# A change to a kernel

A Trainium2 kernel in raw Bass. Each change is traced through the code before it is run; then its result is given, and at the end why.

## The inputs

From the reference program:

~~~python
D_MODEL = 1024
BATCH = 1
SEQ = 1024
DEPTH = 1
DEC_BATCH = 8
DEC_SEQ = 8
PAST_LEN = 2048
PAGE_SIZE = 128
HEAD_DIM = 64
A_WIDTH = D_MODEL // 2
N_HEADS_A = A_WIDTH // HEAD_DIM
IDX_HEADS = 4
IDX_DIM = 64
IDX_SCALE = (IDX_HEADS * IDX_DIM) ** -0.5
ATT_SCALE = HEAD_DIM ** -0.5
TOPK_MAX = 256
Q_BLOCK = 128
REL_BUCKETS = 32
REL_MAX_DIST = 128
HEAD_B = 64
B_WIDTH = D_MODEL // 2
N_HEADS_B = B_WIDTH // HEAD_B
D_DECAY = 64
D_AAA = 64
D_GATE = 128
GN_EPS = 64e-5
D_FF = 4 * D_MODEL
RMS_EPS = 1e-6
RWKV_SPLIT = (B_WIDTH, D_DECAY, B_WIDTH, B_WIDTH, D_AAA, D_GATE)
RWKV_COLS = 3 * B_WIDTH + D_DECAY + D_AAA + D_GATE
RWKV_OFF = 3 * A_WIDTH + IDX_HEADS * IDX_DIM + IDX_DIM + IDX_HEADS
SPLIT_SIZES = (A_WIDTH, A_WIDTH, A_WIDTH, IDX_HEADS * IDX_DIM, IDX_DIM, IDX_HEADS, RWKV_COLS, D_MODEL, D_MODEL)
N_COLS = RWKV_OFF + RWKV_COLS + 2 * D_MODEL
kernel_name = 'hybrid_dsa_rwkv7_gated_step'
~~~

The reference program's inputs, by name, type and shape:

~~~text
x_prompt: float32 [1, 1024, 1024]
x_sample: float32 [8, 8, 1024]
cache_k: float32 [160, 128, 8, 64]
cache_v: float32 [160, 128, 8, 64]
cache_idx_k: float32 [160, 128, 64]
state_wkv: float32 [8, 8, 64, 64]
state_shift: float32 [8, 1024]
page_table: int32 [8, 16]
rel_bias: float32 [32, 8]
norm_mix: float32 [1024]
w_in: float32 [1024, 5700]
rwkv_mu: float32 [1792]
rwkv_w0: float32 [512]
rwkv_w2: float32 [64, 512]
rwkv_a0: float32 [512]
rwkv_a2: float32 [64, 512]
rwkv_g2: float32 [128, 512]
rwkv_k_k: float32 [512]
rwkv_k_a: float32 [512]
rwkv_r_k: float32 [8, 64]
rwkv_ln_w: float32 [512]
rwkv_ln_b: float32 [512]
w_branch_a: float32 [512, 1024]
w_branch_b: float32 [512, 1024]
w_out: float32 [1024, 1024]
norm_mlp: float32 [1024]
w_mlp_in: float32 [1024, 4096]
w_mlp_out: float32 [4096, 1024]
norm_final: float32 [1024]
~~~

## The kernel

This version passes the check below. Parts that the changes do not touch are left out, as marked.

~~~python
import itertools
from contextlib import ExitStack
import concourse.bass as bass
import numpy as np
from concourse import mybir
F32 = mybir.dt.float32
BF16 = mybir.dt.bfloat16
I32 = mybir.dt.int32
ALU = mybir.AluOpType
ACT = mybir.ActivationFunctionType
AX = mybir.AxisListType
ds = bass.ds
D = 1024
KO = D // 128
TP = 1024
NB, ST = 8, 8
TS = NB * ST
NT = TP + TS
NTX = NT + NB
PAST, PAGE = 2048, 128
NPG = PAST // PAGE
HA, DH = 8, 64
HP = HA // 2
# ... lines 24 to 28 left out
W_RW = 1860
W_R, W_WD, W_RK, W_RV, W_AD, W_GD = (W_RW + o for o in (0, 512, 576, 1088, 1600, 1664))
W_GA, W_GB = 3652, 4676
B_QI, B_KI, B_R, B_RK, B_RV, B_LO, B_GD, B_Q, B_K, B_V, NBLK = 0, 2, 3, 7, 11, 15, 16, 17, 21, 25, 29
# ... lines 33 to 43 left out
    def sb(self, name, shape, dt=F32, stack=None):
        return (stack or self.stack).enter_context(self.nc.sbuf_tensor(self._name(name), shape, dt))
    def ps(self, name, shape, stack):
        return stack.enter_context(self.nc.psum_tensor(self._name(name), shape, F32))
    def sem(self, name):
        self.sems.append(self.counts.enter_context(self.nc.semaphore(self._name(name))))
        return self.sems[-1]
# ... lines 51 to 56 left out
                def _(sp):
                    for s in self.sems:
                        sp.sem_clear(s)
    def dram(self, name, shape, dt=F32):
        return self.nc.dram_tensor(name, shape, dt, kind="Internal").ap()
class Chain:
    def __init__(self, eng, sem):
        self.eng, self.sem, self.n, self.seen = eng, sem, 0, 0
    def mark(self, ins):
        self.n += 1
        ins.then_inc(self.sem, 1)
# ... lines 68 to 71 left out
    def done(self, ins):
        self.mark(ins)
        self.wait()
# ... lines 75 to 86 left out
        def _(pool):
            nc.gpsimd.memset(p.ident[:, :], 0.0).then_inc(s, 1)
            nc.gpsimd.memset(p.halves[:, :], 0.0).then_inc(s, 1)
            nc.gpsimd.memset(p.ones[:, :], 1.0).then_inc(s, 1)
            pool.wait_ge(s, 3)
            nc.gpsimd.affine_select(out=p.ident[:, :], in_=p.ident[:, :], compare_op=ALU.not_equal, fill=1.0,
                                    base=0, pattern=[[-1, 128]], channel_multiplier=1).then_inc(s, 1)
            pool.wait_ge(s, 4)
            nc.gpsimd.memset(p.halves[0:64, 0:64], 1.0).then_inc(s, 1)
            pool.wait_ge(s, 5)
            nc.gpsimd.memset(p.halves[64:128, 64:128], 1.0).then_inc(s, 1)
            pool.wait_ge(s, 6)
def settle(p, eng, name):
    eng.sem_inc(p.settled[name])
def load_x(nc, p, x_prompt, x_sample, state_shift):
# ... lines 102 to 105 left out
    turned, kept = p.sem("x_turned"), p.sem("xT_kept")
# ... lines 107 to 109 left out
    xs = x_sample.rearrange("b t d -> (b t) d")
    with own, nc.Block() as block:
# ... lines 112 to 147 left out
        def evacuate(eng, copy, half):
            def one(n, b, rows):
                eng.wait_ge(turned, n + 1)
                src = ps[:, b, half, :].rearrange("p (k t) -> p k t", k=4)[:, :, 0:rows]
# ... lines 152 to 157 left out
        def _(act):
            evacuate(act, nc.scalar.copy, 0)
        @block.vector
        def _(dve):
            evacuate(dve, nc.vector.tensor_copy, 1)
def norm_t(nc, p, x, gain, out=None):
# ... lines 164 to 170 left out
    g_in, squared, summed, rooted, chain = (p.sem(n) for n in ("gain_in", "squared", "summed", "rooted", "norm_chain"))
    with own, nc.Block() as block:
        @block.sync
        def _(sp):
            with nc.allow_non_contiguous_dma(reason="one gain per channel"):
                sp.dma_start(g[:, :], gain.rearrange("(k p) -> p k", p=128)).then_inc(g_in, 16)
        @block.gpsimd
        def _(pool):
            nc.gpsimd.memset(eps[:, :], 1e-6).then_inc(g_in, 1)
# ... lines 180 to 194 left out
        def _(pe):
            n = 0
            for c, (t0, w) in enumerate(CH):
                for k in range(KO):
                    pe.wait_ge(squared, n + 1)
                    nc.tensor.matmul(ps[:, c, 0:w], p.ones[:, :], sq[:, n % 4, 0:w], start=(k == 0),
                                     stop=(k == KO - 1)).then_inc(summed, 1)
                    n += 1
        @block.vector
        def _(dve):
            chain_ = Chain(dve, chain)
            dve.wait_ge(g_in, 17)
            for c, (t0, w) in enumerate(CH):
                dve.wait_ge(rooted, c + 1)
                chain_.done(nc.vector.reciprocal(rs[:, c, 0:w], rs[:, c, 0:w]))
                for k in range(KO):
                    chain_.mark(nc.vector.scalar_tensor_tensor(
                        out=out[:, k, t0:t0 + w], in0=x[:, k, t0:t0 + w], scalar=g[:, k:k + 1],
                        in1=rs[:, c, 0:w], op0=ALU.mult, op1=ALU.mult))
            chain_.wait()
NI = TP // 128
SEARCHED = [i for i in range(NI) if (i + 1) * 128 > TOPK]
S_OFF = {i: sum((j + 1) * 128 for j in SEARCHED if j < i) for i in SEARCHED}
S_ALL = sum((i + 1) * 128 for i in SEARCHED)
M_OFF = [sum((j + 1) * 128 for j in range(i)) for i in range(NI + 1)]
NKS = PAST + TS
def causal_masks(nc, p, stack):
# ... lines 222 to 224 left out
    with nc.Block() as block:
        @block.gpsimd
        def _(pool):
# ... lines 228 to 233 left out
            nc.gpsimd.affine_select(out=v, in_=v, compare_op=ALU.is_ge, fill=NEG, base=0,
                                    pattern=[[-ST, NB], [-1, ST]], channel_multiplier=1).then_inc(s, 1)
            pool.wait_ge(s, 4)
            nc.gpsimd.affine_select(out=v, in_=v, compare_op=ALU.is_ge, fill=NEG, base=ST - 1,
# ... lines 238 to 244 stand in the diff
    SLOTS, RING = 4, 4
    w = sb("w_pr", [128, SLOTS, KO * 128])
    stage = sb("stage_pr", [128, 2, NTX])
    qi, kw = sb("qi", [128, 2, NTX]), sb("kw", [68, NTX])
    ki = sb("ki", [128, NT])
    rel = sb("relu_dots", [128, RING, 512])
    pt = sb("page_ids", [1, NB * NPG], I32)
    pages = sb("idx_pages", [128, NB, NPG * 64])
    kt = sb("idx_keys_T", [128, 2, TP])
    qw = sb("qi_and_weights", [128, 2 * IH, TS])
# ... lines 255 to 278 stand in the diff
    page_in = [[p.sem(f"ps_page_in{b}_{by}") for by in ("sp", "act")] for b in range(NB)]
# ... lines 280 to 288 stand in the diff
    NU = len(units)
    tiles = [(j, 128, p.sc[:, S_OFF[i]:S_OFF[i] + (i + 1) * 128]) for j, i in enumerate(SEARCHED)]
# ... lines 291 to 297 stand in the diff
            .then_inc(page_in[b][by], 16)
    with own, nc.Block() as block:
        @block.sync
        def _(sp):
            def weights():
                for n, (parts, _, _) in enumerate(blocks):
# ... lines 304 to 306 left out
                    for c0, src in parts:
                        dst = w[:, n % SLOTS, :].rearrange("p (k c) -> p k c", k=KO)[:, :, c0:c0 + src.shape[1]]
                        sp.dma_start(dst, src.rearrange("(k p) c -> p k c", p=128)).then_inc(w_ready[n % SLOTS], 16)
            def key_pages():
                yield 0.0
                sp.wait_ge(S["pt_in"], 16)
                for n, (b, g) in enumerate((b, g) for b in range(NB) for g in BY_SP):
                    yield 1.1 * n
                    load_page(sp, b, g, 0)
            def once():
                yield -2.0
                sp.dma_start(pt[:, :], page_table.rearrange("b (o g) -> o (b g)", o=1)).then_inc(S["pt_in"], 16)
# ... lines 319 to 324 stand in the diff
                sp.dma_start(shift_sample, last[1:1 + NB, :]).then_inc(S["last_out"], 16)
                yield 18.0
                sp.wait_ge(S["kw_stored"], 16)
                for e in range(2):
                    sp.dma_start(ki[64 * e:64 * e + 64, :], p.proj[B_KI, 0:64, 0:NT]).then_inc(S["ki_in"], 16)
# ... lines 330 to 335 left out
                sp.dma_start(p.bias_d.rearrange("h p m -> p h m"), eb[:, :, :]).then_inc(S["nb_kept"], 16)
                yield NEW + 1.0
                sp.wait_ge(S["q_stored"], 32)
                for h in range(IH):
                    for e in range(2):
                        src = p.proj[B_QI + h // 2, 64 * (h % 2):64 * (h % 2) + 64, TP:NT]
# ... lines 342 to 347 stand in the diff
            sp.wait_ge(S["s_mask"], 1)
            for h in range(2):
                sp.dma_start(p.msk_d[:, h * ST:h * ST + ST, :], msk[:, :]).then_inc(S["m_kept"], 16)
            sp.wait_ge(S["m_kept"], 32)
            sp.wait_ge(S["h_kept"], 16)
# ... lines 353 to 358 stand in the diff
            def project():
                loads = [0] * SLOTS
                for n, (parts, width, _) in enumerate(blocks):
                    loads[n % SLOTS] += len(parts)
                    wk = w[:, n % SLOTS, :].rearrange("p (k c) -> p k c", k=KO)
                    for c, (t0, m) in enumerate(CHX):
                        q = 3 * n + c
                        for half in range(2):
# ... lines 367 to 369 left out
                            if half == 0 and q >= 2:
                                pe.wait_ge(S["kept"], q - 1)
# ... lines 372 to 416 left out
            def turn_pages(b, half):
# ... lines 418 to 422 left out
                else:
                    pe.wait_ge(S["kt_made"], 2 * b + half - 1)
# ... lines 425 to 428 left out
            def dots_past(b):
                s = b % 2
                pe.wait_ge(S["kt_made"], 2 * b + 2)
                pe.wait_ge(S["staged"], b + 1)
                if b >= 2:
                    pe.wait_ge(S["weighed"], 2 * b - 2)
                for g in range(NPG):
                    r0 = 64 * (g % 2)
                    o = s * 256 + (g // 2) * 32
                    ins = MM(B[:, 2 + g % 2, o:o + 32], kt[r0:r0 + 64, s, (g // 2) * 128:(g // 2) * 128 + 128],
# ... lines 439 to 452 stand in the diff
                        pe.wait_ge(S["scores_kept"], q - 1)
# ... lines 454 to 457 left out
            weave(project(), bias(), turn_last(), turn_kw(), dots_new(), past())
        @block.scalar
# ... lines 460 to 466 stand in the diff
                        act.wait_ge(S["made"], q + 1)
                        if n == 0:
# ... lines 469 to 479 stand in the diff
            def keep_last():
                yield 10.5
                act.wait_ge(S["last_turned"], 1)
                nc.scalar.copy(last[:, :], B[0:1 + NB, 2:4, :].rearrange("p a c -> p (a c)")).then_inc(S["last_kept"], 1)
            def key_pages():
                yield 0.0
                act.wait_ge(S["pt_in"], 16)
                for n, (b, g) in enumerate((b, g) for b in range(NB) for g in BY_ACT):
                    yield 1.2 * n
                    load_page(act, b, g, 1)
            def relu():
# ... lines 491 to 496 stand in the diff
                    nc.scalar.activation(rel[0:m, u % RING, 0:n], B[0:m, u % RING, 0:n], ACT.Relu).then_inc(S["relued"], 1)
# ... lines 498 to 511 stand in the diff
            ch = Chain(dve, S["chain"])
            ch.mark(V.memset(cnt[:, :], 0.0))
            ch.mark(V.memset(zeros[:, :], 0.0))
            ch.mark(V.memset(p.lo[TS:128, nj - 1:nj], 0.0))
            ch.done(V.memset(p.hi[TS:128, nj - 1:nj], 0.0))
            V.memset(eb[:, :, NE:NW], 0.0).then_inc(S["nb_sub"], 1)
# ... lines 518 to 524 left out
            for g in range(3):
# ... lines 526 to 528 left out
                src = B[0:r, g % 2, 0:a * 128].rearrange("p (a c) -> p a c", a=a)[:, :, 0:68]
                V.tensor_copy(kn[0:r, 4 * g:4 * g + a, :], src).then_inc(S["kw_rows"], 1)
# ... lines 531 to 570 left out
                V.tensor_copy(p.ss[0:TS, q * 512:q * 512 + 512], B[0:TS, 4 + q % 2, :]).then_inc(S["scores_kept"], 1)
# ... lines 572 to 597 left out
            for i in range(NI):
                if i not in SEARCHED:
# ... lines 600 to 606 stand in the diff
                ch.mark(nc.vector.scalar_tensor_tensor(out=t, in0=x, scalar=p.lo[0:m, j:j + 1], in1=a,
                                                       op0=ALU.is_gt, op1=ALU.subtract))
# ... lines 609 to 614 left out
                out = msk[:, :] if i is None else p.mask[:, M_OFF[i]:M_OFF[i + 1]]
                ins = nc.vector.tensor_scalar(out, a, 1.0, -NEG, ALU.subtract, ALU.mult)
                if i is None:
                    ins.then_inc(S["s_mask"], 1)
                else:
                    ch.done(ins)
RD = -float(np.exp(-0.5))
VECS = ("w0", "a0", "k_k", "k_a", "r_k", "ln_w", "ln_b", "mu_r", "mu_k", "mu_v")
CK = 64
NC = TP // CK
LV = 5
def rwkv_constants():
# ... lines 627 to 634 left out
    half = lambda m: np.concatenate([m[0:64, 0:64], m[0:64, 0:64]], 0)
# ... lines 636 to 651 left out
def rwkv(nc, p, a, wkv_prompt, wkv_sample, const_d):
    own = ExitStack()
    w_in = a["w_in"]
    def sb(name, shape, dt=F32):
        return p.sb(name, shape, dt, stack=own)
    _, at = rwkv_constants()
    cst = sb("rwkv_const", [128, max(e for _, e in at.values())])
    def const(n):
# ... lines 660 to 669 stand in the diff
    lw, av, c, c2 = (sb(n, [128, NT]) for n in ("log_decay", "a_rate", "cum", "cum_before"))
    e1, e2, e3 = c, c2, lw
    kk, nrm, kn = (sb(n, [128, NT]) for n in ("kk", "kk_norm", "k_new"))
    bon, y = sb("bonus", [128, NT]), dif[2]
# ... lines 674 to 704 left out
    GB, TB, AVB, WXB, EB, SB, YB = 0, 1, 2, 3, 4, 6, 7
# ... lines 706 to 708 left out
    ROUND = {
# ... lines 710 to 716 left out
        "s_kept": NC - 1, "y1_made": 2, "y1_kept": 2, "so_made": 1, "so_kept": 1,
# ... lines 718 to 724 stand in the diff
    HS = [slice(64 * h, 64 * h + 64) for h in range(2)]
    Q = [slice(32 * q, 32 * q + 32) for q in range(4)]
    CROSS = ((0, 0), (1, 1), (0, 1), (1, 0))
    def mix_parts(x, d):
        xs_, ds_ = x[:, TP:NT].rearrange("p (b t) -> p b t", b=NB), d[:, TP:NT].rearrange("p (b t) -> p b t", b=NB)
        return [(d[:, 1:TP], x[:, 0:TP - 1], x[:, 1:TP]), (ds_[:, :, 1:ST], xs_[:, :, 0:ST - 1], xs_[:, :, 1:ST]),
                (ds_[:, :, 0], x[:, NT:NTX], xs_[:, :, 0])]
    def state(c_):
        return nf[:, 0, :] if c_ == 1 else st[:, c_, :]
# ... lines 734 to 754 stand in the diff
                    sp.wait_ge(S["bon_done"], i * 3)
                    sp.wait_ge(S["turned"], i * NI)
                    sp.wait_ge(S["s_turned"], i)
                for dst, blk, n in ((raw[1], B_RK, "raw_k"), (raw[0], B_R, "raw_r"), (raw[2], B_RV, "raw_v")):
                    sp.dma_start(dst[:, :], p.proj[blk + i]).then_inc(S[n], 16)
            def load_states(i):
                if i:
                    sp.wait_ge(S["out_s"], i * 32)
                for h in range(2):
# ... lines 764 to 769 stand in the diff
                    load_raw(i + 1)
# ... lines 771 to 785 left out
        def _(pool):
            ch = Chain(pool, S["pool"])
            ch.done(nc.gpsimd.memset(eps_gn[:, :], 64e-5))
            ch.done(nc.gpsimd.memset(xw[:, :, :], 0.0))
            for i in range(HP):
                if i:
                    pool.wait_ge(S["round_made"], i)
                for x_, d, n in ((raw[0], dif[0], "raw_r"), (raw[2], dif[2], "raw_v")):
                    pool.wait_ge(S[n], i * 16 + 16)
                    for o, i0, i1 in mix_parts(x_, d):
                        nc.gpsimd.tensor_tensor(o, i0, i1, ALU.subtract).then_inc(S["pool_dif"], 1)
                    nc.gpsimd.tensor_scalar(d[:, 0:1], x_[:, 0:1], -1.0, None, ALU.mult).then_inc(S["pool_dif"], 1)
        @block.tensor
        def _(pe):
            MM = nc.tensor.matmul
            steps = iter([(n, k) for n in range(NU) for k in range(KO)])
            def gate(count):
                for n, k in itertools.islice(steps, count):
                    w = CH[n // (2 * KO)][1]
                    if k == 0:
                        pe.wait_ge(gate_w[n % 2], 16 * (n // 2) + 16)
                        if n % (2 * KO) == 0:
                            pe.wait_ge(S["h_in"], 16 * (n // (2 * KO)) + 16)
                        if n:
                            pe.wait_ge(S["gate_kept"], n)
                    ins = MM(B[:, GB, 0:w], gw[:, n % 2, k, :], hc[:, k, 0:w], start=(k == 0), stop=(k == KO - 1))
                    if k == KO - 1:
                        ins.then_inc(S["gate_made"], 1)
            def prelude(i):
# ... lines 815 to 831 left out
                gate(16)
                pe.wait_ge(S["act_sa"], i * 6 + 6)
                pe.wait_ge(S["rk_made"], i + 1)
# ... lines 835 to 841 stand in the diff
                for t in (2 * g, 2 * g + 1):
# ... lines 843 to 1041 left out
            def normalise(i):
# ... lines 1043 to 1053 left out
                        .then_inc(S["gn_var"], 1)
                for c_, (t0, w) in enumerate(CH):
# ... lines 1056 to 1065 stand in the diff
                for g in range(4):
                    products(i, g)
                for l in range(LV):
                    for L in range(2):
                        level_p(i, L, l)
                    if l < 2:
# ... lines 1072 to 1083 stand in the diff
                    last_x(i, L)
# ... lines 1085 to 1102 left out
                for step in range(4, 9):
# ... lines 1104 to 1107 left out
                    if step < 8:
                        gate(2)
                normalise(i)
# ... lines 1111 to 1120 stand in the diff
                act.dma_start(gw[:, n % 2, :, :], w_in[:, col:col + 128].rearrange("(k p) c -> p k c", p=128))\
                    .then_inc(gate_w[n % 2], 16)
            def load_h(c_):
                t0, w = CH[c_]
                act.dma_start(hc[:, :, 0:w], p.h_d[:, :, t0:t0 + w].rearrange("k p t -> p k t")).then_inc(S["h_in"], 16)
            def keep_gate(n):
                c_, m = divmod(n, 2 * KO)
                t0, w = CH[c_]
                act.wait_ge(S["gate_made"], n + 1)
# ... lines 1130 to 1133 left out
                nc.scalar.activation(gr[:, n % 2, 0:w], B[:, GB, 0:w], ACT.Sigmoid).then_inc(S["gate_kept"], 1)
# ... lines 1135 to 1138 left out
            def prelude(i):
# ... lines 1140 to 1157 left out
                keep_gate(12 * i + 1)
                act.wait_ge(S["c_ready"], i + 1)
                nc.scalar.activation(f[:, :], fa[:, :], ACT.Exp).then_inc(S["act_exp"], 1)
                nc.scalar.activation(e2[:, :], c2[:, :], ACT.Exp).then_inc(S["act_exp"], 1)
# ... lines 1162 to 1168 stand in the diff
                if t >= 4:
# ... lines 1170 to 1176 left out
            def keep_values(i, g):
                act.wait_ge(S["av_made"], i * 4 + g + 1)
                src = B[:, AVB, (g % 2) * 256:(g % 2) * 256 + 256].rearrange("p (j c) -> p j c", j=4)
                nc.scalar.copy(wa[:, g % 2, :, 0:64], src).then_inc(S["av_kept"], 1)
# ... lines 1181 to 1200 left out
            def keep_y(i, g):
                act.wait_ge(S["rp_kept"], i * 4 + g + 1)
                dst = y[:, g * 256:g * 256 + 256].rearrange("p (t e c) -> p e t c", t=2, e=2)
                src = B[:, EB:EB + 2, 384:512].rearrange("p e (t c) -> p e t c", t=2)
                nc.scalar.copy(dst, src).then_inc(S["y0_kept"], 1)
# ... lines 1206 to 1209 left out
            for i in range(HP):
# ... lines 1211 to 1220 stand in the diff
                    assemble(i, L)
# ... lines 1222 to 1242 left out
                nc.scalar.copy(y[:, TP:NT], B[:, 5, 0:TS]).then_inc(S["s_yk"], 1)
# ... lines 1244 to 1256 left out
            keep_gate(NU - 1)
            for b in range(2):
                act.wait_ge(gate_out[b], 16 * (NU // 2))
        @block.vector
# ... lines 1261 to 1267 stand in the diff
                ch.done(V.tensor_scalar(d[:, 0:1], x[:, 0:1], -1.0, None, ALU.mult))
                return V.scalar_tensor_tensor(out=x[:, 0:NT], in0=d[:, :], scalar=mu, in1=x[:, 0:NT], op0=ALU.mult,
                                              op1=ALU.add)
            def prelude(i):
# ... lines 1272 to 1276 left out
                ch.mark(V.scalar_tensor_tensor(out=r, in0=dif[0][:, :], scalar=vs[:, 7:8], in1=r, op0=ALU.mult,
                                               op1=ALU.add))
                ch.mark(V.scalar_tensor_tensor(out=v, in0=dif[2][:, :], scalar=vs[:, 9:10], in1=v, op0=ALU.mult,
# ... lines 1280 to 1285 stand in the diff
                ch.done(V.tensor_tensor(cp, cp, mm[:, :].rearrange("p (t o) -> p t o", o=1)
                                        .to_broadcast([128, NC, CK]), ALU.subtract))
                ch.mark(V.tensor_tensor(fa[:, 0:NC - 1], cp[:, 0:NC - 1, CK - 1], mm[:, 1:NC], ALU.add))
                ch.mark(V.tensor_copy(fa[:, NC - 1:NC], c[:, TP - 1:TP]))
                ch.mark(V.tensor_copy(fa[:, NC:NC + NB], c[:, TP + ST - 1:NT:ST]))
                ch.done(V.tensor_tensor(c2[:, :], c[:, :], lw[:, :], ALU.subtract))
                dve.sem_inc(S["c_ready"])
# ... lines 1293 to 1377 left out
            def sample(i, step):
# ... lines 1379 to 1427 left out
                elif step == 7:
# ... lines 1429 to 1435 left out
                    V.tensor_tensor(y[:, TP:NT], y[:, TP:NT], B[:, 4, 0:TS], ALU.add).then_inc(S["s_ya"], 1)
            def normalise(i):
# ... lines 1438 to 1450 left out
                for c_, (t0, w) in enumerate(CH):
# ... lines 1452 to 1464 stand in the diff
                    keep_products(i, g)
# ... lines 1466 to 1488 left out
BUCKETS, MAX_DIST = 32, 128
NE, NW = 383, 384
SCALE = DH ** -0.5
def bucket_one_hot():
# ... lines 1493 to 1496 left out
    one = (np.arange(BUCKETS)[:, None] == b[None, :]).astype(np.float32)
    return np.ascontiguousarray(one[:, ::-1])
def weave(*streams):
    ahead = [[next(s), n, s] for n, s in enumerate(streams)]
    while ahead:
        first = min(ahead)
        try:
            first[0] = next(first[2])
        except StopIteration:
            ahead.remove(first)
# ... lines 1507 to 1509 left out
def attention(nc, p, k_prompt, v_prompt, k_sample, v_sample, cache_k, cache_v, page_table):
    own = ExitStack()
    def sb(name, shape, dt=F32):
        return p.sb(name, shape, dt, stack=own)
# ... lines 1514 to 1537 left out
    T = p.ps("turn_ps", [128, 512], own)
# ... lines 1539 to 1542 left out
    OS, BK = M[:, 0:128], M[:, 128:256]
# ... lines 1544 to 1547 left out
    number = {t: n for n, t in enumerate(turns)}
# ... lines 1549 to 1554 left out
    S = {n: p.sem("at_" + n) for n in names}
    k_in = [p.sem(f"at_k_in{j}") for j in range(2)]
    v_in = [p.sem(f"at_v_in{j}") for j in range(NQ)]
    HS = [slice(64 * h, 64 * h + 64) for h in range(2)]
# ... lines 1559 to 1870 left out
            def keep_keys():
                for J in range(NB * NQ):
                    b, j = divmod(J, NQ)
                    for c in (1, 3):
                        yield b + 0.2 * j + 0.05 * c + 0.001
                        act.wait_ge(S["k_turned"], J * HP + c + 1)
                        if J >= 2:
                            act.wait_ge(S["scored"], J - 1)
                        nc.scalar.copy(ktb[:, J % 2, c, :], KT[:, 1, :]).then_inc(S["kt_act"], 1)
# ... lines 1880 to 1940 left out
                V.tensor_scalar(ng[:, s:s + 1], mx[:, h, 0:1], last, -1.0, ALU.max, ALU.mult).then_inc(S["kept"], 1)
# ... lines 1942 to 1973 left out
            def keep_keys():
                for J in range(NB * NQ):
                    b, j = divmod(J, NQ)
                    for c in (0, 2):
                        yield b + 0.2 * j + 0.05 * c + 0.001
                        dve.wait_ge(S["k_turned"], J * HP + c + 1)
                        if J >= 2:
                            dve.wait_ge(S["scored"], J - 1)
                        V.tensor_copy(ktb[:, J % 2, c, :], KT[:, 0, :]).then_inc(S["kt_dve"], 1)
# ... lines 1983 to 2041 left out
                        V.tensor_copy(p.att_t[HS[h], :, TP + b * ST:TP + b * ST + ST], src).then_inc(S["done"], 1)
# ... lines 2043 to 2045 left out
class Halves:
    SLOTS, SUMS = 3, 2
# ... lines 2048 to 2057 left out
        self.w_in = [p.sem(f"w_in_{tag}{s}") for s in range(self.SLOTS)]
        self.made, self.by_act, self.by_dve = (p.sem(f"{n}_{tag}") for n in ("made", "kept_act", "kept_dve"))
        self.summed = p.sem("summed_" + tag)
        self.chain = p.sem("chain_" + tag)
# ... lines 2062 to 2066 left out
        keep = self.kinds[u] == "keep"
# ... lines 2068 to 2084 left out
        V = self.nc.vector
# ... lines 2086 to 2091 left out
    def multiply(self, pe, u, right, before=None):
# ... lines 2093 to 2119 left out
        top, low = rows
# ... lines 2121 to 2138 left out
def merge_and_mlp(nc, p, x1, w_a, w_b, w_out, gain, w_1, w_2):
    own = ExitStack()
    H2, R, LO, HI = KO // 2, FF // D, slice(0, 544), slice(544, 1088)
    A, BR, OUT, ML = 0, H2, 2 * H2, 3 * H2
# ... lines 2143 to 2148 left out
    rw_t, gate = hm[:, 0:HP, :], hm[:, HP:KO, :]
# ... lines 2150 to 2165 left out
    gate_in = [p.sem(f"mm_gate_in{n}") for n in range(2)]
    with own, nc.Block() as block:
# ... lines 2168 to 2197 left out
        def _(pool):
            nc.gpsimd.memset(eps[:, :], 1e-6).then_inc(eps_set, 1)
            nc.gpsimd.memset(rs[:, :], 0.0).then_inc(eps_set, 1)
# ... lines 2201 to 2277 left out
        def _(dve):
# ... lines 2279 to 2331 left out
            for j in range(H2):
                u, top, low = OUT + j, hm[:, j, :], hm[:, j + H2, :]
# ... lines 2334 to 2353 left out
            for r in range(R):
                for j in range(H2):
                    u = ML + r * KO + j
                    top, low = rows = (hid[:, j, :], hid[:, j + H2, :])
# ... lines 2358 to 2385 left out
def norm_rows_out(nc, p, x, gain, y_prompt, y_sample):
# ... lines 2387 to 2393 left out
    gain_in, eps_set, turned, squared, rooted, chain, kept = (
# ... lines 2395 to 2400 left out
    with own, nc.Block() as block:
        @block.gpsimd
        def _(pool):
            nc.gpsimd.memset(eps[:, :], 1e-6).then_inc(eps_set, 1)
        @block.tensor
        def _(pe):
            for n in range(N):
                if n >= 4:
                    pe.wait_ge(kept, n - 3)
                for k in range(KO):
                    ins = nc.tensor.transpose(ps[0:W[n], n % 4, k * 128:k * 128 + 128],
                                              x[:, k, n * 128:n * 128 + W[n]], p.ident[:, :])
                ins.then_inc(turned, 1)
# ... lines 2414 to 2428 left out
        def _(dve):
            ch = Chain(dve, chain)
            dve.wait_ge(gain_in, 16)
            for n in range(N):
                dve.wait_ge(rooted, n + 1)
                ch.done(nc.vector.reciprocal(rv[0:W[n], n:n + 1], rt[0:W[n], n:n + 1]))
                if n >= 4:
                    dve.wait_ge(out[n % 4], 16 * (n // 4))
                nc.vector.scalar_tensor_tensor(out=rows[0:W[n], n % 4, :], in0=ps[0:W[n], n % 4, :],
                                               scalar=rv[0:W[n], n:n + 1], in1=gain_rows[0:W[n], :], op0=ALU.mult,
                                               op1=ALU.mult).then_inc(kept, 1)
        @block.sync
        def _(sp):
            sp.dma_start(gain_rows[:, :], bass.AP(gain.tensor, 0, [[0, 128], [1, D]])).then_inc(gain_in, 16)
            for n in range(N):
                sp.wait_ge(kept, n + 1)
                dst = yp[n * 128:n * 128 + 128, :] if n < NI else ys
                sp.dma_start(dst, rows[0:W[n], n % 4, :]).then_inc(out[n % 4], 16)
            for s in range(4):
                sp.wait_ge(out[s], 16 * len(range(s, N, 4)))
def hybrid_step(nc, a, o, const_d, one_hot):
    stack = ExitStack()
    p = Prog(nc, stack)
    p.proj = p.dram("proj_T", (NBLK, 128, NTX))
# ... lines 2453 to 2457 left out
    p.msk_d = p.dram("mask_of_sample", (NB, 2 * ST, NKS), BF16)
# ... lines 2459 to 2464 stand in the diff
            p.sc = p.sb("scores", [128, S_ALL], stack=first)
            p.ss = p.sb("scores_sample", [TS, NKS], stack=first)
            p.lo = p.sb("lower_end", [128, len(SEARCHED) + 1], stack=first)
            p.hi = p.sb("upper_end", [128, len(SEARCHED) + 1], stack=first)
            p.stage(causal_masks, first)
# ... lines 2470 to 2476 stand in the diff
            p.near = p.sb("near", [128, HA, 256], stack=seen)
            p.near_k = p.sb("near_of_sample", [128, 128 + ST], stack=seen)
            p.stage(attention, o["k_prompt"], o["v_prompt"], o["k_sample"], o["v_sample"], a["cache_k"], a["cache_v"],
                    a["page_table"])
# ... lines 2481 to 2511 left out
~~~

## The check

Each version is built for the chip and then run in the instruction-level simulator with its race detector on. The run must end, and the outputs must be finite and agree with the reference within bounds. A version can fail by a data race, a semaphore race, a deadlock, NaN or inf, wrong values, a read of memory that it has not written, or a refusal by the build. The simulator fills memory that was never written with NaN and refuses most reads of bytes that still belong to an earlier tile.

## Change 1, to the kernel above

~~~diff
--- before.py
+++ after.py
@@ -238,7 +238,7 @@
                                     pattern=[[ST, NB], [0, ST]], channel_multiplier=-1).then_inc(s, 1)
             pool.wait_ge(s, 5)
 def project_score_select(nc, p, w_in, rel_bias, one_hot, idxk_prompt, idxk_sample, cache_idx_k, page_table, shift_prompt,
-                         shift_sample):
+                         shift_sample, a):
     own = ExitStack()
     def sb(name, shape, dt=F32):
         return p.sb(name, shape, dt, stack=own)
@@ -255,24 +255,25 @@
     qws = sb("qi_and_weights_of_batch", [128, 2, 2 * IH * ST])
     wd = sb("weighed_dots", [128, 2, NPG * IH * ST])
     sct = sb("scores_T", [128, NPG, TS])
-    last = sb("last_rows", [1 + NB, D])
+    last = rel.rearrange("p a c -> p (a c)")[0:1 + NB, 0:D]
+    low, gd, mul = sb("lora_in", [128, NTX]), sb("gate_in", [128, NTX]), sb("mu_lora", [128, 2])
     nj = len(SEARCHED) + 1
     mid, cnt = sb("mid", [128, nj]), sb("count", [128, nj])
     up, down = sb("is_lower_end", [128, nj], I32), sb("is_upper_end", [128, nj], I32)
-    above = sb("above", [128, NKS])
     flat = pages.rearrange("p b c -> p (b c)")
-    ties, rank = flat[:, 0:NKS], flat[:, NKS:2 * NKS]
+    above, ties, rank = (flat[:, n * NKS:n * NKS + NKS] for n in range(3))
     zeros = sb("zeros", [128, 1])
     msk = sb("sample_mask", [TS, NKS], BF16)
     oh, rb = sb("one_hot", [BUCKETS, NE]), sb("rel_bias_sb", [BUCKETS, HA])
     rbb = sb("rel_bias_wide", [BUCKETS, HA, 128])
     eb = sb("bias_by_distance", [128, HA, NW])
+    dif = eb.rearrange("p h m -> p (h m)")[:, 0:NT]
     B = p.ps("first_banks", [128, 8, 512], own)
     kn = p.kw_rows
     names = ("made", "kept", "kw_stored", "q_stored", "ki_in", "qw_in", "pt_in", "last_turned", "last_kept", "last_out",
              "h_kept", "nb_in", "nb_wide", "nb_made", "nb_sub", "nb_kept", "kw_turned", "kw_rows", "idxk_out", "dotted",
              "relued", "added", "pages_turned", "kt_made", "staged", "past_dotted", "weighed", "summed", "backed",
-             "scores_kept", "chain", "s_mask", "m_kept")
+             "scores_kept", "chain", "s_mask", "m_kept", "vec_in", "pool", "mixed", "bent", "lora_kept")
     S = {n: p.sem("ps_" + n) for n in names}
     w_ready = [p.sem(f"ps_w_in{s}") for s in range(SLOTS)]
     stored = [p.sem(f"ps_stored{s}") for s in range(2)]
@@ -280,9 +281,9 @@
     def col(c, n=128):
         return [(0, w_in[:, c:c + n])]
     blocks = [(col(W_KI, 68), 68, B_KI)] + [(col(W_QI + 128 * j), 128, B_QI + j) for j in range(2)]
+    blocks += [([(0, w_in[:, W_WD:W_WD + 64]), (64, w_in[:, W_AD:W_AD + 64])], 128, B_LO), (col(W_GD), 128, B_GD)]
     for c, b in ((W_R, B_R), (W_RK, B_RK), (W_RV, B_RV), (W_Q, B_Q), (W_K, B_K), (W_V, B_V)):
         blocks += [(col(c + 128 * j), 128, b + j) for j in range(4)]
-    blocks += [(col(W_GD), 128, B_GD), ([(0, w_in[:, W_WD:W_WD + 64]), (64, w_in[:, W_AD:W_AD + 64])], 128, B_LO)]
     NBK = len(blocks)
     units = [(i, h, c, min(512, (i + 1) * 128 - c)) for i in SEARCHED for h in range(IH)
              for c in range(0, (i + 1) * 128, 512)] + [(NI, h, 0, TS) for h in range(IH)]
@@ -291,7 +292,7 @@
     tiles.append((nj - 1, TS, p.ss[0:TS, :]))
     BY_ACT = [g for g in range(NPG) if g % 3 == 2]
     BY_SP = [g for g in range(NPG) if g % 3 != 2]
-    CHUNK, NEW, ITEM, PASTS, BATCH = 4.9, 46.0, 0.75, 84.0, 5.0
+    CHUNK, NEW, ITEM, PASTS, BATCH = 4.9, 46.0, 0.5, 68.0, 1.3
     def load_page(eng, b, g, by):
         page = eng.value_load(pt[0:1, b * NPG + g:b * NPG + g + 1], min_val=0, max_val=cache_idx_k.shape[0] - 1)
         eng.dma_start(pages[:, b, g * 64:g * 64 + 64], cache_idx_k[ds(page, 1), :, :].rearrange("a p d -> (a p) d"))\
@@ -319,6 +320,11 @@
                 yield -0.5
                 sp.dma_start(oh[:, :], one_hot).then_inc(S["nb_in"], 16)
                 sp.dma_start(rb[:, :], rel_bias).then_inc(S["nb_in"], 16)
+                mu = a["rwkv_mu"]
+                with nc.allow_non_contiguous_dma(reason="one number per channel"):
+                    sp.dma_start(mul[0:64, 0:1], mu[512:576].rearrange("(p o) -> p o", o=1)).then_inc(S["vec_in"], 16)
+                    sp.dma_start(mul[64:128, 0:1], mu[1600:1664].rearrange("(p o) -> p o", o=1)).then_inc(S["vec_in"], 16)
+                    sp.dma_start(mul[:, 1:2], mu[1664:1792].rearrange("(p o) -> p o", o=1)).then_inc(S["vec_in"], 16)
                 yield 12.0
                 sp.wait_ge(S["last_kept"], 1)
                 sp.dma_start(shift_prompt, last[0:1, :]).then_inc(S["last_out"], 16)
@@ -342,6 +348,13 @@
                         sp.dma_start(qw[64 * e:64 * e + 64, h, :], src).then_inc(S["qw_in"], 16)
                     src = p.proj[B_KI, 64 + h:65 + h, TP:NT].to_broadcast([128, TS])
                     sp.dma_start(qw[:, IH + h, :], src).then_inc(S["qw_in"], 16)
+                yield PASTS + 1.0
+                mu = a["rwkv_mu"]
+                with nc.allow_non_contiguous_dma(reason="one number per channel"):
+                    for n, src in enumerate((a["rwkv_w0"], a["rwkv_a0"], a["rwkv_k_k"], a["rwkv_k_a"],
+                                             a["rwkv_r_k"].rearrange("h d -> (h d)"), a["rwkv_ln_w"], a["rwkv_ln_b"],
+                                             mu[0:512], mu[576:1088], mu[1088:1600])):
+                        sp.dma_start(p.vec[:, :, n], src.rearrange("(c p) -> p c", p=128)).then_inc(S["vec_in"], 16)
                 yield PASTS + NB * BATCH + 20.0
                 sp.dma_start(p.h_d.rearrange("k p t -> p k t"), p.hT[:, :, 0:NT]).then_inc(S["h_kept"], 16)
             weave(once(), weights(), key_pages())
@@ -353,6 +366,24 @@
             sp.wait_ge(S["nb_kept"], 16)
             sp.wait_ge(S["idxk_out"], 32)
             sp.wait_ge(S["last_out"], 32)
+        @block.gpsimd
+        def _(pool):
+            G = nc.gpsimd
+            ch = Chain(pool, S["pool"])
+            pool.wait_ge(S["vec_in"], 16 * 3)
+            pool.wait_ge(S["nb_kept"], 16)
+            for n, x in enumerate((low, gd)):
+                pool.wait_ge(S["kept"], 3 * (4 + n))
+                xs, ds_ = (t[:, TP:NT].rearrange("p (b t) -> p b t", b=NB) for t in (x, dif))
+                ch.mark(G.tensor_tensor(dif[:, 1:TP], x[:, 0:TP - 1], x[:, 1:TP], ALU.subtract))
+                ch.mark(G.tensor_tensor(ds_[:, :, 1:ST], xs[:, :, 0:ST - 1], xs[:, :, 1:ST], ALU.subtract))
+                ch.mark(G.tensor_tensor(ds_[:, :, 0], x[:, NT:NTX], xs[:, :, 0], ALU.subtract))
+                ch.done(G.tensor_scalar(dif[:, 0:1], x[:, 0:1], -1.0, None, ALU.mult))
+                ch.done(G.tensor_scalar(dif[:, :], dif[:, :], mul[:, n:n + 1], None, ALU.mult))
+                G.tensor_tensor(x[:, 0:NT], x[:, 0:NT], dif[:, :], ALU.add).then_inc(S["mixed"], 1)
+                pool.wait_ge(S["mixed"], n + 1)
+            pool.wait_ge(S["vec_in"], 16 * 13)
+            ch.done(G.tensor_scalar(p.vec[:, :, 10], p.vec[:, :, 3], -1.0, 1.0, ALU.mult, ALU.add))
         @block.tensor
         def _(pe):
             MM = nc.tensor.matmul
@@ -439,14 +470,15 @@
                              qws[r0:r0 + 64, s, 0:32], start=True, stop=True)
                 ins.then_inc(S["past_dotted"], 1)
             def past():
-                for b in range(NB):
-                    for half in range(2):
-                        yield PASTS + BATCH * b + 1.2 * half
+                for b in range(NB + 1):
+                    for half in range(2 if b < NB else 0):
+                        yield PASTS + BATCH * b + 0.2 * half
                         turn_pages(b, half)
-                    yield PASTS + BATCH * b + 3.0
-                    dots_past(b)
+                    if b:
+                        yield PASTS + BATCH * b + 0.6
+                        dots_past(b - 1)
                 for q in range(NPG // 4):
-                    yield PASTS + BATCH * NB + 4.0 + 2.0 * q
+                    yield PASTS + BATCH * NB + 2.0 + 0.5 * q
                     if q == 0:
                         pe.wait_ge(S["summed"], 2 * NB)
                     if q >= 2:
@@ -460,7 +492,7 @@
         def _(act):
             def keep():
                 for n, (_, width, blk) in enumerate(blocks):
-                    m_ = n - 3
+                    m_ = n - 5
                     for c, (t0, m) in enumerate(CHX):
                         q = 3 * n + c
                         yield CHUNK * (q + 1) + 0.05
@@ -469,11 +501,15 @@
                             dst = kw[:, :]
                         elif n < 3:
                             dst = qi[:, n - 1, :]
+                        elif n < 5:
+                            dst = (low, gd)[n - 3][:, :]
                         else:
                             dst = stage[:, m_ % 2, :]
                             if c == 0 and m_ >= 2:
                                 act.wait_ge(stored[m_ % 2], 16 * (m_ // 2))
                         nc.scalar.copy(dst[:, t0:t0 + m], B[0:width, 6 + q % 2, 0:m]).then_inc(S["kept"], 1)
+                    if n in (3, 4):
+                        continue
                     act.wait_ge(S["kept"], 3 * n + 3)
                     sem = S["kw_stored"] if n == 0 else S["q_stored"] if n < 3 else stored[m_ % 2]
                     act.dma_start(p.proj[blk, 0:width, :], dst).then_inc(sem, 16)
@@ -491,6 +527,8 @@
                 for u, (i, h, c, n) in enumerate(units):
                     yield NEW + ITEM * u + 0.3
                     act.wait_ge(S["dotted"], u + 1)
+                    if u == 0:
+                        act.wait_ge(S["last_out"], 32)
                     if u >= RING:
                         act.wait_ge(S["added"], u - RING + 1)
                     m = 128 if i < NI else TS
@@ -498,14 +536,22 @@
             def keep_keys():
                 for b in range(NB):
                     for half in range(2):
-                        yield PASTS + BATCH * b + 1.2 * half + 0.6
+                        yield PASTS + BATCH * b + 0.2 * half + 0.1
                         act.wait_ge(S["pages_turned"], 2 * b + half + 1)
                         if b >= 2:
                             act.wait_ge(S["past_dotted"], b - 1)
                         nc.scalar.copy(kt[:, b % 2, half * 512:half * 512 + 512], B[:, half, :]).then_inc(S["kt_made"], 1)
-            weave(keep(), keep_last(), key_pages(), relu(), keep_keys())
+            def bend():
+                for n, (x, func) in enumerate(((low[0:64, 0:NT], ACT.Tanh), (gd[:, 0:NT], ACT.Sigmoid))):
+                    yield PASTS + NB * BATCH + 30.0 + 10.0 * n
+                    act.wait_ge(S["mixed"], n + 1)
+                    nc.scalar.activation(x, x, func).then_inc(S["bent"], 1)
+                    act.wait_ge(S["bent"], n + 1)
+                    act.dma_start(p.proj[(B_LO, B_GD)[n]], (low, gd)[n][:, :]).then_inc(S["lora_kept"], 16)
+            weave(keep(), keep_last(), key_pages(), relu(), keep_keys(), bend())
             for s in range(2):
-                act.wait_ge(stored[s], 16 * ((NBK - 3) // 2))
+                act.wait_ge(stored[s], 16 * ((NBK - 5) // 2))
+            act.wait_ge(S["lora_kept"], 32)
         @block.vector
         def _(dve):
             V = nc.vector
@@ -600,7 +646,7 @@
                     if i:
                         ch.mark(nc.vector.memset(p.mask[:, M_OFF[i]:M_OFF[i] + i * 128], 0.0))
                     ch.mark(nc.vector.tensor_copy(p.mask[:, M_OFF[i] + i * 128:M_OFF[i + 1]], p.neg_p[:, :]))
-            for j, m, x in tiles:
+            for j, m, x in tiles[-1:] + tiles[:-1]:
                 n = x.shape[1]
                 a, t, r, c = above[0:m, 0:n], ties[0:m, 0:n], rank[0:m, 0:n], cnt[0:m, j:j + 1]
                 ch.done(nc.vector.tensor_scalar(a, x, p.hi[0:m, j:j + 1], 0.0, ALU.is_gt, ALU.add, accum_out=c))
@@ -660,10 +706,9 @@
         return cst[:, at[n][0]:at[n][1]]
     low = sb("lora_in", [128, NTX])
     gd = sb("gate_in", [128, NTX])
-    mul = sb("mu_lora", [128, 2])
     w2a2 = sb("w2_a2", [128, 512])
     g2 = sb("g2", [128, 512])
-    vec = sb("vectors", [128, HP, len(VECS) + 1])
+    vec = p.vec
     raw = [sb(f"raw_{n}", [128, NTX]) for n in "rkv"]
     dif = [sb(f"prev_minus_{n}", [128, NT]) for n in "rkv"]
     r, k, v = (x[:, 0:NT] for x in raw)
@@ -718,7 +763,7 @@
         "s_turned": 1, "s_rows": 1, "s_am": 1, "s_ak": 1, "s_pm": 2, "s_pk": 2, "s_xm": 2, "s_xk": 2,
         "ss_turned": 1, "ss_kept": 1, "s_gm": 1, "s_gk": 1, "s_um": 1, "s_uk": 1, "s_uvm": 1, "s_sm": 1, "s_ym": 1,
         "s_yk": 1, "s_ya": 1, "s_sk": 1, "s_ot": 1, "s_ok": 2}
-    S = {n: p.sem("rw_" + n) for n in (*ROUND, "once_in", "lora_act", "lora_dve", "pool", "dve", "h_in", "gate_made",
+    S = {n: p.sem("rw_" + n) for n in (*ROUND, "once_in", "lora_in", "pool", "dve", "h_in", "gate_made",
                                        "gate_kept")}
     gate_w = [p.sem(f"rw_gate_w{b}") for b in range(2)]
     gate_out = [p.sem(f"rw_gate_out{b}") for b in range(2)]
@@ -734,21 +779,9 @@
     with own, nc.Block() as block:
         @block.sync
         def _(sp):
-            sp.dma_start(cst[:, :], const_d).then_inc(S["once_in"], 16)
-            sp.dma_start(low[:, :], p.proj[B_LO]).then_inc(S["once_in"], 16)
-            sp.dma_start(gd[:, :], p.proj[B_GD]).then_inc(S["once_in"], 16)
-            sp.dma_start(w2a2[0:64, :], a["rwkv_w2"]).then_inc(S["once_in"], 16)
-            sp.dma_start(w2a2[64:128, :], a["rwkv_a2"]).then_inc(S["once_in"], 16)
-            sp.dma_start(g2[:, :], a["rwkv_g2"]).then_inc(S["once_in"], 16)
-            mu = a["rwkv_mu"]
-            with nc.allow_non_contiguous_dma(reason="one number per channel"):
-                for n, src in enumerate((a["rwkv_w0"], a["rwkv_a0"], a["rwkv_k_k"], a["rwkv_k_a"],
-                                         a["rwkv_r_k"].rearrange("h d -> (h d)"), a["rwkv_ln_w"], a["rwkv_ln_b"],
-                                         mu[0:512], mu[576:1088], mu[1088:1600])):
-                    sp.dma_start(vec[:, :, n], src.rearrange("(c p) -> p c", p=128)).then_inc(S["once_in"], 16)
-                sp.dma_start(mul[0:64, 0:1], mu[512:576].rearrange("(p o) -> p o", o=1)).then_inc(S["once_in"], 16)
-                sp.dma_start(mul[64:128, 0:1], mu[1600:1664].rearrange("(p o) -> p o", o=1)).then_inc(S["once_in"], 16)
-                sp.dma_start(mul[:, 1:2], mu[1664:1792].rearrange("(p o) -> p o", o=1)).then_inc(S["once_in"], 16)
+            sp.dma_start(low[:, :], p.proj[B_LO]).then_inc(S["lora_in"], 16)
+            sp.dma_start(w2a2[0:64, :], a["rwkv_w2"]).then_inc(S["lora_in"], 16)
+            sp.dma_start(w2a2[64:128, :], a["rwkv_a2"]).then_inc(S["lora_in"], 16)
             def load_raw(i):
                 if i:
                     sp.wait_ge(S["tilde"], i)
@@ -764,6 +797,9 @@
                     src = a["state_wkv"][:, 2 * i + h, :, :].rearrange("b v k -> v b k")
                     sp.dma_start(sn[:, :, h * 64:h * 64 + 64], src).then_inc(S["state_in"], 16)
             load_raw(0)
+            sp.dma_start(cst[:, :], const_d).then_inc(S["once_in"], 16)
+            sp.dma_start(gd[:, :], p.proj[B_GD]).then_inc(S["once_in"], 16)
+            sp.dma_start(g2[:, :], a["rwkv_g2"]).then_inc(S["once_in"], 16)
             load_states(0)
             for i in range(HP):
                 if i + 1 < HP:
@@ -835,7 +871,7 @@
                 for c_, (t0, w) in enumerate(CH):
                     MM(B[:, HI + c_, 0:w], p.halves[:, :], bon[:, t0:t0 + w], start=True, stop=True)\
                         .then_inc(S["pe_bon"], 1)
-                gate(24)
+                gate(16)
             def products(i, g):
                 if g >= 2:
                     pe.wait_ge(S["a_kept"], i * 8 + 2 * (g - 2) + 2)
@@ -1056,10 +1092,11 @@
                     MM(B[:, HI + c_, 0:w], g2[:, i * 128:i * 128 + 128], gd[:, t0:t0 + w], start=True, stop=True)\
                         .then_inc(S["pe_g"], 1)
                 gate(4)
-            pe.wait_ge(S["lora_act"], 2)
-            pe.wait_ge(S["lora_dve"], 4)
+            pe.wait_ge(S["lora_in"], 16 * 3)
             for i in range(HP):
                 prelude(i)
+                if i == 0:
+                    pe.wait_ge(S["once_in"], 16 * 3)
                 pe.wait_ge(S["tilde"], i + 1)
                 pe.wait_ge(S["bon_done"], i * 3 + 3)
                 pe.wait_ge(S["act_nrm"], i * 3 + 3)
@@ -1072,12 +1109,12 @@
                         turn(i, 2 * l)
                     elif l < 4:
                         weigh_values(i, l - 2)
-                    gate(2)
+                    gate(3 if l < 4 else 2)
                     for L in range(2):
                         level_x(i, L, l)
                     if l < 2:
                         turn(i, 2 * l + 1)
-                    gate(1 if l < 4 else 2)
+                    gate(2)
                 for L in range(2):
                     last_p(i, L)
                 for L in range(2):
@@ -1111,10 +1148,6 @@
             gate(8)
         @block.scalar
         def _(act):
-            act.wait_ge(S["lora_dve"], 2)
-            nc.scalar.activation(low[0:64, 0:NT], low[0:64, 0:NT], ACT.Tanh).then_inc(S["lora_act"], 1)
-            act.wait_ge(S["lora_dve"], 4)
-            nc.scalar.activation(gd[:, 0:NT], gd[:, 0:NT], ACT.Sigmoid).then_inc(S["lora_act"], 1)
             def load_gate(n):
                 m = n % (2 * KO)
                 col = W_GA + m * 128 if m < KO else W_GB + (m - KO) * 128
@@ -1162,7 +1195,7 @@
                 nc.scalar.activation(e3[:, :], c[:, :], ACT.Exp, scale=-1.0).then_inc(S["act_exp"], 1)
                 act.wait_ge(S["act_exp"], i * 4 + 3)
                 nc.scalar.activation(e1[:, :], c[:, :], ACT.Exp).then_inc(S["act_exp"], 1)
-                for n in range(2, 6):
+                for n in range(2, 5):
                     keep_gate(12 * i + n)
             def keep_rows(i, t):
                 act.wait_ge(S["turned"], i * NI + t + 1)
@@ -1211,10 +1244,11 @@
                 prelude(i)
                 for t in range(4):
                     keep_rows(i, t)
-                keep_gate(12 * i + 6)
+                keep_gate(12 * i + 5)
                 for g in range(2):
                     keep_values(i, g)
-                keep_gate(12 * i + 7)
+                for n in range(6, 8):
+                    keep_gate(12 * i + n)
                 for L in range(2):
                     keep_last_p(i, L)
                 for L in range(2):
@@ -1261,7 +1295,6 @@
         def _(dve):
             V = nc.vector
             ch = Chain(dve, S["dve"])
-            dve.wait_ge(S["once_in"], 19 * 16)
             def mix(x, d, mu):
                 for o, i0, i1 in mix_parts(x, d):
                     ch.mark(V.tensor_tensor(o, i0, i1, ALU.subtract))
@@ -1280,6 +1313,8 @@
                                                op1=ALU.add))
                 dve.wait_ge(S["act_sa"], i * 6 + 3)
                 ch.done(V.tensor_scalar(lw[:, :], lw[:, :], RD, None, ALU.mult))
+                if i == 0:
+                    dve.wait_ge(S["once_in"], 16 * 3)
                 ch.done(V.tensor_tensor_scan(c[:, :], const("reset"), lw[:, :], 0.0, ALU.mult, ALU.add))
                 cp = c[:, 0:TP].rearrange("p (t s) -> p t s", s=CK)
                 ch.done(V.tensor_copy(mm[:, :], cp[:, :, CK // 2 - 1]))
@@ -1452,13 +1487,6 @@
                     dve.wait_ge(S["pe_g"], i * 3 + (3 if c_ == 0 else c_ + 1))
                     ins = V.tensor_tensor(kn[:, t0:t0 + w], y[:, t0:t0 + w], B[:, HI + c_, 0:w], ALU.mult)
                 ins.then_inc(S["round_made"], 1)
-            mix(low, dif[1], mul[:, 0:1]).then_inc(S["lora_dve"], 1)
-            dve.wait_ge(S["lora_dve"], 1)
-            dve.sem_inc(S["lora_dve"])
-            mix(gd, dif[1], mul[:, 1:2]).then_inc(S["lora_dve"], 1)
-            ch.done(V.tensor_scalar(vec[:, :, 10], vec[:, :, 3], -1.0, 1.0, ALU.mult, ALU.add))
-            dve.wait_ge(S["lora_dve"], 3)
-            dve.sem_inc(S["lora_dve"])
             for i in range(HP):
                 prelude(i)
                 for g in range(4):
@@ -2459,6 +2487,7 @@
     with stack:
         p.stage(constants)
         p.mask = p.sb("mask", [128, M_OFF[-1]], BF16)
+        p.vec = p.sb("vectors", [128, HP, len(VECS) + 1])
         with ExitStack() as first:
             p.hT = p.sb("hT", [128, KO, NTX], stack=first)
             p.kw_rows = p.sb("kw_rows", [128, NI + 1, 68], stack=first)
@@ -2470,7 +2499,7 @@
             p.stage(load_x, a["x_prompt"], a["x_sample"], a["state_shift"])
             p.stage(norm_t, p.hT, a["norm_mix"])
             p.stage(project_score_select, a["w_in"], a["rel_bias"], one_hot, o["idxk_prompt"], o["idxk_sample"],
-                    a["cache_idx_k"], a["page_table"], o["shift_prompt"], o["shift_sample"])
+                    a["cache_idx_k"], a["page_table"], o["shift_prompt"], o["shift_sample"], a)
         p.stage(rwkv, a, o["wkv_prompt"], o["wkv_sample"], const_d)
         p.att_t = p.sb("att_T", [128, HP, NT])
         with ExitStack() as seen:
~~~

### Trace

1. Diff in order.
- Signature gains `a`. `last` becomes a view of `rel`; `low`, `gd`, `mul` are new; `above` joins `ties`, `rank` in `flat` (pages); `dif` is a view of `eb`.
- Semaphores `vec_in`, `pool`, `mixed`, `bent`, `lora_kept` are new.
- The two lora blocks move to n = 3 and 4; timing constants change.
- SP gains three `mul` loads and ten `p.vec` loads, all on `vec_in`.
- A gpsimd program mixes `low` and `gd`; `past()` delays the dots by one batch; `keep` uses `n - 5`; `relu` waits on `last_out`; `bend` is new; the tile order rotates.
- In rwkv, `vec` is `p.vec`, the loads split into `lora_in` and `once_in`, the lora work goes, and the gate counts change.
- `hybrid_step` allocates `p.vec` before `first`.

2. View sizes. `rel` holds 4*512 = 2048 columns and `last` uses 1024 on 9 rows. `eb` holds 8*384 = 3072 and `dif` uses 1088. `flat` holds 8*16*64 = 8192 and three pieces of 2112 end at 6336. All are inside their tensors.

3. `last` over `rel`: can a relu overwrite rows still being stored? ACT writes `last` itself, SP stores both pieces with `then_inc(S["last_out"], 16)`, and `relu` has `if u == 0: act.wait_ge(S["last_out"], 32)`. Both increments are needed. SP issues those stores at 12.0 after `last_kept`, which ACT gives at 10.5, before 46.3. No cycle arises, and that wait orders the overwrite.

4. `dif` over `eb`: the pool has `pool.wait_ge(S["nb_kept"], 16)`, and the one store of `eb` increments it by 16. The writers of `eb` precede that store through the chain that SP waits on (some lines left out). The overwrite follows the store's landing.

5. `above` in `flat`: the selection loop writes it after the search. Whether the search lines write `above` before the last page is turned is in left-out lines, and is not guessed at.

6. `vec_in`. First three increments, emitted at -0.5: `mul[0:64, 0:1]`, `mul[64:128, 0:1]`, `mul[:, 1:2]`, each `.then_inc(S["vec_in"], 16)`. Ten more on the same semaphore at `yield PASTS + 1.0` (69.0). The pool first waits `pool.wait_ge(S["vec_in"], 16 * 3)`, then, after the mixing, `16 * 13`.
Question: can the ten later loads be issued before the pool has passed 48? What SP waits on between is `pt_in`, `last_kept`, `kw_stored`, `q_stored`, and those in left-out lines. The pool increments only `pool` and `mixed`. The printed waiter on `mixed` outside the pool is ACT's `bend`, at 68 + 10.4 + 30 = 108.4, past 69. None of the printed SP waits depends on the pool, nor is there any wait on `vec_in` in SP.
So, unless a wait in left-out lines orders them, up to thirteen loads can be in flight on one semaphore. The Trainium skill's DMA page states that completion is not FIFO per issuing engine, and that two DMAs in flight sharing a semaphore let a wait pass before the earlier one has landed. Without such a wait, for instance, two `mul` loads landing fully (32) and one `p.vec` load (16) give 48 while `mul[:, 1:2]` is outstanding; the pool then may read `mul[:, n:n + 1]` unlanded. In practice the first three have far more time, but nothing on the printed lines orders it. On the printed lines the wait for 48 can be met by different increments: likely a semaphore race.

7. Is the pattern avoided elsewhere? `last_out`, `lora_in` and `once_in` are waited at their full totals of 32, 48 and 48. `page_in` is per batch and queue. The wait of 208 on `vec_in` is a total too. The wait of 48 is a partial one, and no printed wait gates its later increments.

8. Pool arithmetic. For n = 0, `kept` ≥ 12 covers block 3, for n = 1 it is 15, block 4. Three marked subtractions read `x` and write separate columns of `dif`; `ch.done` waits for four. The scaling is finished before the add, and `mixed` n+1 is waited before `dif` is rewritten. Operands are SBUF, legal for GpSimd.

9. `bend`: ACT waits `mixed`, activates, waits its own `bent`, then stores. The final `lora_kept` 32 is the total of two stores. `stage` counts: 29 - 5 = 24 blocks, 12 per slot, matching `(NBK - 5) // 2`.

10. `past()`: at b the PE turns pages b and then runs `dots_past(b - 1)`. ACT's copy for b ≥ 2 waits `past_dotted` ≥ b - 1, meaning dots 0 to b-2, which the PE issues in iteration b - 1, before turning b. At b = 8 only `dots_past(7)` runs. No cycle in the printed waits.

11. Gates. The prelude drops 8 steps; the level loops go from 5*2 + 4 + 2 = 16 to 4*3 + 2 + 5*2 = 24. The total per round is unchanged. Unit 5 ends on step 8, in l = 1's first gate; unit 6 starts in its second gate, after `turn(i, 3)`, which is what ACT's fourth `keep_rows` needs. Unit 6 ends on step 16 in l = 3, after both `weigh_values`, so `keep_values` can finish first. Unit 7 ends at 24. This is consistent.

12. rwkv loads: PE waits `lora_in` 48 before `low` and `w2a2`; `once_in` 48 precedes the DVE's scan and the PE's products. `vec` is complete once the pool has passed 208 and written column 10 in the earlier stage. Removed `lora_act` and `lora_dve` waits have no printed remnant.

13. Weighing: the only defect on the printed lines is step 6. If no left-out wait orders the loads, it exists on every schedule as an unordered count, which a race detector reports even when the early loads land first. Left-out lines (the search, SP's other waits) leave some doubt. The forecast is a semaphore race on `vec_in` at the pool's wait for 48.

Verdict before the run: it fails with a semaphore race (chance of passing: 22 in 100).

### Result

The version deadlocked.

~~~text
DeadlockException: Deadlock detected!
simulate(): machine quiescent with 10 timeline(s) still parked — deadlock:
  Core 0: PE waits for SP, SP waits for PE.
  The program has branches, so an instruction said to be still to come may never run.
  Core 0: PE is stuck at I-2373 (EventSemaphore, just before kernel.py:457): ps_page_in7_sp (Sem174) is 64 and must be >= 176. SP I-1743 (DMACopy, kernel.py:298) would add 16, but comes 5 instructions after I-1729, where SP is stuck; 6 more instructions would add to it.
  Core 0: SP is stuck at I-1729 (DMACopy, kernel.py:310): ps_made (Sem116) is 16 and must be >= 18. PE I-2434 (Matmult, kernel.py:404) would add 1, but comes 54 instructions after I-2373, where PE is stuck; 70 more instructions would add to it.
  Core 0: ACT is stuck at I-3871 (EventSemaphore, just before kernel.py:543): ps_pages_turned (Sem138) is 14 and must be >= 15. PE I-2377 (Matmult, kernel.py:457) would add 1, but comes 4 instructions after I-2373, where PE is stuck; 1 more instruction would add to it.
  Core 0: PL is stuck at I-4524 (EventSemaphore, just after kernel.py:386): barrier_Pool_Activation_PE_DVE_SP_gather (Sem96) is 0 an
~~~

## Trying a fix

The message shows PE waiting for 176 on ps_page_in7_sp: eleven loads of 16, of which four (64) are issued. SP stands at a weight load needing ps_made 18, while PE has given 16. In SP's key_pages the line `yield 1.1 * n` puts batch 7 (n = 77 to 87) at 84.7 to 95.7. The four issued end at 88.0; the weight load likely sits at 18 * 4.9 = 88.2 (its yield is left out). PE turns batch 7 at 68 + 7 * 1.3 = 77.1, before chunks 16 and 17. The old constants gave 119. The CHUNK, NEW, ITEM, PASTS, BATCH line set this off. ACT waits behind PE; the Pool line is cut. The page loads must precede that weight wait. Spacing them closer does so and keeps the new schedule. The doubt of step 6 also stands: ten loads follow the three counted by 48, and no printed wait gates them.

~~~diff
--- before.py
+++ after.py
@@ -313,5 +313,5 @@
                 sp.wait_ge(S["pt_in"], 16)
                 for n, (b, g) in enumerate((b, g) for b in range(NB) for g in BY_SP):
-                    yield 1.1 * n
+                    yield 0.75 * n
                     load_page(sp, b, g, 0)
             def once():
@@ -350,4 +350,5 @@
                     sp.dma_start(qw[:, IH + h, :], src).then_inc(S["qw_in"], 16)
                 yield PASTS + 1.0
+                sp.wait_ge(S["vec_in"], 16 * 3)
                 mu = a["rwkv_mu"]
                 with nc.allow_non_contiguous_dma(reason="one number per channel"):
~~~

The last SP page load moves to 0.75 * 87 = 65.25, before the first page turn at 68, so no weight wait on a later PE chunk can stand in front of it. The new wait for 48 on SP counts only loads that SP issued earlier, so it closes no cycle, and the ten later increments follow the counted three. Risks are the left-out DVE search, which may write `above` over pages too early, left-out yields, and the gate counts of the next stage. A pass is likelier than not. Chance of passing: 68 in 100.

The patched version failed with a data race.

~~~text
RaceCondition: Single-core race (core 0)
WRITE(idx_pages) without proper synchronization with prior op READ(idx_pages) which is DVE instruction #566, but this WRITE is only synchronized with DVE instructions through #565.
Prior Instruction I-4432 : DVE TensorScalarPtr wait:S[ps_chain]>=9 out=[dt.bfloat16@sample_mask_set:[[2112, 64], [1, 2112]]] in=[dt.float32@idx_pages_set:[[8192, 64], [1, 2112]], 1, 1000000000000000000000000000000] op0=AluOpType.subtract reverse0=False op1=AluOpType.mult reverse1=False apply_transpose=False is_tensor_scalar_addr=False is_scalar_tensor_tensor=False is_tensor_tensor_scan=False negate_second_output=False  update:S[ps_s_mask]++1
[cut]
~~~

### A second try, on top of the first

The first deadlock is gone: the run reached the mask writes of the selection loop. Another fault that it hid now shows. The message names DVE instruction #566, which reads idx_pages and writes sample_mask; a later write of idx_pages is synchronized only through #565. Its text is cut before the writer. The change makes `above` a view of `flat` and puts the sample first with `tiles[-1:] + tiles[:-1]`. For the sample, `tensor_scalar(out, a, ...)` reads `above` and increments only `s_mask`; the other branch uses `ch.done(ins)`. The first prompt tile then writes `above` with only the chain waited for. Before, the sample came last and no tile followed. A repair can make DVE wait for that read. A wait on `s_mask` at the increment does so and keeps the order.

~~~diff
--- before.py
+++ after.py
@@ -664,4 +664,5 @@
                 if i is None:
                     ins.then_inc(S["s_mask"], 1)
+                    dve.wait_ge(S["s_mask"], 1)
                 else:
                     ch.done(ins)
~~~

The sample branch runs once and gives the single increment that DVE then waits for, so the wait cannot hang, and SP's own wait for 1 is unchanged. Every later write of `above` follows the read. Later tiles already end in `ch.done`. What remains is chiefly a stage that has not run yet: rwkv with its new gate counts and split loads, whose steps 11 and 12 agree on the printed lines but rest partly on left-out ones. Chance of passing: 74 in 100.

The patched version passed the check.

The run confirms the page spacing and the `s_mask` wait together; the patched version was not run on a chip. Both reported faults are gone. The `vec_in` wait was never tested alone. "The page loads must precede that weight wait" is too strong: a later `PASTS` or larger `BATCH` would also serve. The weight key of 88.2 was a guess at left-out lines.

## Why change 1 failed

`weave` emits the smallest key first, and that order is then the queue's program order. Before the change, batch 7's first page turn had key 84 + 35 = 119, later than SP's last page at 95.7, and that protected these loads. The rule comes from the printed `weave` and the message. A chip would hang too, since each engine runs its own stream and the waits are unsatisfiable; the debugging page names that as a cause of hangs.

The second fault has its own rule, which the check enforces even within DVE: a tile that several iterations reuse may be rewritten there only after a wait or an explicit drain that covers its last reader. Whether a chip would meet this race is not shown, because the reader and the next tile's write are both on DVE's one in-order queue. An increment on `s_mask` is no such wait for DVE, because DVE does not wait for it here before the next tile's write. The sample's place at the end of the loop had protected that read.

The trace in hindsight. Step 10 stopped too early. Its sentences on `past_dotted` hold, but it checked only that semaphore and closed with "No cycle in the printed waits", while step 1 had passed over "timing constants change". The keys were taken as timing hints. Comparing `yield 1.1 * n` over 88 loads with `PASTS + BATCH * b` showed PE asking for pages that SP emits later, among weight loads that need PE's chunks. The exact waits are in left-out lines, but `SLOTS` = 4 and `page_in` point to them.

Step 1's rotated tile order was never traced in a later step, nor was the sample's mask read of `above`, which step 5 came near. The second run shows that the check objects to it. Step 13's claim that step 6 is the only defect on the printed lines is therefore false.

On the printed lines of change 1, no wait orders the ten later increments after Pool's wait for 48 or after the three increments that it counts; left-out lines may. The wait added on SP puts them after those three. But this is not the fault that either run reported. In the first run Pool stood at the closing barrier, past both `vec_in` waits, and no race was reported, although step 13 expected one. The patched version waits there, so its pass does not show that the check needs the wait. The DMA page's shared-semaphore hazard needs the DMAs to be in flight together; no chip run shows whether it is met here.

To carry over. When a change moves the keys of streams that a merge such as `weave` turns into program order, compare the last producer's key on one engine with the first consumer's on another, batch by batch. Then check whether the producer's queue has an earlier wait for work that stands behind the consumer's wait. When it also reorders a loop over shared tiles, check that a wait covers the final reads of the iteration that used to be last before the next one writes.
